# Modulated token mixer with recurrence, convolutions, window pooling and final norm

A Trainium2 kernel in Tile, and a series of changes to it. Each change is traced through the code, then its result is given.

The kernel normalizes and modulates 2048 tokens in four blocks of 512, keeps the transposed activations as high and low F32R parts in `hb`, and projects them per 128-channel quarter with three matmul passes. Groups a to d then run a bidirectional gated recurrence, a short gated convolution, a 31-tap convolution with layer norm and pointwise product, and a windowed mean over a 32 by 64 grid, in the order listed in `JOBS`. Results pass through DRAM tiles, are multiplied by SiLU gates into `cat_d`, and the last loop applies `w_out`, the residual and the final norm to 16 row tiles. TensorE accumulates in one-bank PSUM tiles from the pools `pm`, `pa` and `pg`, while ScalarE and VectorE evacuate them. Tile generates the semaphores, and tiles of one tag take turns in that tag's `bufs` slots, in the order of their first writes.

## The inputs

The reference program's inputs, by name, type and shape:

~~~text
x: float32 [1, 2048, 1024]
c: float32 [1, 1024]
ctx: float32 [1, 256, 1024]
c_ctx: float32 [1024]
mod_w: float32 [1, 1024, 3072]
mod_b: float32 [1, 3072]
norm_g: float32 [1, 1024]
w_in: float32 [1, 1024, 5632]
w_out: float32 [1, 2048, 1024]
a_conv: float32 [1, 2, 4, 512]
a_wr: float32 [1, 2, 8, 64, 64]
a_br: float32 [1, 2, 512]
a_wi: float32 [1, 2, 8, 64, 64]
a_bi: float32 [1, 2, 512]
a_lam: float32 [1, 2, 512]
b_conv: float32 [1, 3, 512]
c_conv: float32 [1, 31, 512]
c_ln_g: float32 [1, 512]
c_ln_b: float32 [1, 512]
c_pw: float32 [1, 512, 512]
c_pw_b: float32 [1, 512]
d_w: float32 [1, 4, 128, 128]
d_b: float32 [1, 4, 128]
d_scale: float32 [1, 512]
final_g: float32 [1024]
~~~

## The kernel

This version passes the check below.

~~~python
from contextlib import ExitStack
import concourse.bass as bass
import concourse.tile as tile
from concourse import mybir
from concourse.masks import make_identity
from concourse._compat import with_exitstack
F32 = mybir.dt.float32
F32R = mybir.dt.float32r
AF = mybir.ActivationFunctionType
ALU = mybir.AluOpType
MUL, ADD, SUB = ALU.mult, ALU.add, ALU.subtract
P = 128
T = 2048
D = 1024
TC = 256
W = 512
NK = D // P
NQ = W // P
NB = T // 512
GW = 64
GR = T // GW
WINS = (2, 4, 8, 16)
RG_C = 8.0
RMS_EPS = 1e-6
LN_EPS = 1e-5
R_C, R_CK, R_MODB, R_NG, R_ACONV, R_BR, R_BI, R_LAM, R_BCONV, R_CCONV = 0, 2, 4, 10, 12, 20, 22, 24, 26, 29
R_LNG, R_LNB, R_PWB, R_DB, R_DSC, R_ALL = 60, 61, 62, 63, 64, 65
R_EARLY = 12
URGENT = 1000000
JOBS = (
    "X0 Y0 c0 G6 B0 G1 G5 A0 D1 b0 G3 G0 C1 B1 A1 G7 G2 C2 c1 c2 G4 A2 C3 b1 B2 D0 D2 c3 A3 d0 D3 B3 a0 "
    "F2 d1 F0 a1 b2 F3 F1 a2 b3 d2"
)
VA, ZA, BB, BC, BV, ZB, CA, CG, ZC, DV, ZD = range(11)
@with_exitstack
def flow_backbone_kernel(
    ctx: ExitStack, tc: tile.TileContext, x, c, ctx_in, c_ctx, mod_w, mod_b, norm_g, w_in, w_out,
    a_conv, a_wr, a_br, a_wi, a_bi, a_lam, b_conv, c_conv, c_ln_g, c_ln_b, c_pw, c_pw_b,
    d_w, d_b, d_scale, final_g, inv_cnt, out,
):
    nc = tc.nc
    PSUM = bass.MemoryType.PSUM
    const = ctx.enter_context(tc.tile_pool(name="const", bufs=1))
    big = ctx.enter_context(tc.tile_pool(name="big", bufs=4))
    mid = ctx.enter_context(tc.tile_pool(name="mid", bufs=3))
    wst_p = ctx.enter_context(tc.tile_pool(name="wst", bufs=2))
    wp = ctx.enter_context(tc.tile_pool(name="wp", bufs=3))
    lru_p = ctx.enter_context(tc.tile_pool(name="lru", bufs=4))
    acc_p = ctx.enter_context(tc.tile_pool(name="acc", bufs=1))
    zp = ctx.enter_context(tc.tile_pool(name="zp", bufs=3))
    bp = ctx.enter_context(tc.tile_pool(name="bp", bufs=2))
    sm = ctx.enter_context(tc.tile_pool(name="sm", bufs=2))
    dram = ctx.enter_context(tc.tile_pool(name="dram", bufs=1, space=bass.MemoryType.DRAM))
    pm = ctx.enter_context(tc.tile_pool(name="pm", bufs=4, space=PSUM))
    pa = ctx.enter_context(tc.tile_pool(name="pa", bufs=2, space=PSUM))
    pg = ctx.enter_context(tc.tile_pool(name="pg", bufs=2, space=PSUM))
    def l4(name, dt=F32, shape=(P, 1024)):
        return lru_p.tile(list(shape), dt, tag="l4", name=name)
    def z2(name, shape=(P, 512)):
        return zp.tile(list(shape), F32, tag="z2", name=name)
    def b2(name):
        return bp.tile([P, 512], F32, tag="b2", name=name)
    def mid_t(name, shape, dt=F32):
        return mid.tile(list(shape), dt, tag="mid", name=name)
    def main_ps(name):
        return pm.tile([P, 512], F32, tag="pm", name=name)
    def aux_ps(name):
        return pa.tile([P, 512], F32, tag="pa", name=name)
    def gate_ps(name):
        return pg.tile([P, 512], F32, tag="pg", name=name)
    def follow(later, earlier, reason):
        dep = mybir.DependencyInfo(mybir.DependencyClass.NoSync, mybir.DependencyReason.DATA)
        tc.add_manual_dep(later.ins, earlier.ins.name, dep, reason=reason)
    def split(hi, lo, src, sub=None):
        nc.scalar.activation(hi, src, AF.Copy)
        (sub or nc.vector).tensor_tensor(lo, src, hi.bitcast(F32), op=SUB)
    rows1 = z2("rows1", shape=(R_EARLY, W))
    for eng, r, n, src in (
        (nc.scalar, R_C, 2, c.rearrange("b (h w) -> (b h) w", w=W)),
        (nc.scalar, R_CK, 2, c_ctx.rearrange("(h w) -> h w", w=W)),
        (nc.gpsimd, R_MODB, 6, mod_b.rearrange("l (h w) -> (l h) w", w=W)),
        (nc.gpsimd, R_NG, 2, norm_g.rearrange("l (h w) -> (l h) w", w=W)),
    ):
        with tc.high_priority(offset=3 * URGENT):
            eng.dma_start(rows1[r : r + n, :], src)
    modw_t = [big.tile([P, NK, D], F32, tag="big", name=f"modw{part}") for part in range(2)]
    def load_modw(kk):
        for part in (1, 0):
            e = part * D + 256 * kk
            nc.sync.dma_start(
                modw_t[part][:, :, 256 * kk : 256 * kk + 256],
                mod_w[0, :, e : e + 256].rearrange("(k p) e -> p k e", p=P),
            )
    xs = [[l4(f"xt{i}") for i in range(4)]]
    def load_x(b):
        for i in range(4):
            nc.sync.dma_start(xs[b][i], x[0, (4 * b + i) * P : (4 * b + i + 1) * P, :])
    with tc.high_priority(offset=2 * URGENT):
        load_modw(0)
        load_x(0)
        for kk in range(1, 4):
            load_modw(kk)
    ident = const.tile([P, P], F32, name="ident")
    with tc.high_priority(offset=3 * URGENT):
        make_identity(nc, ident)
    onesm = const.tile([P, P], F32R, name="onesm")
    nc.scalar.activation(onesm, ident, AF.Copy, bias=1.0 / W, scale=0.0)
    fixed = const.tile([P, 4], F32, name="fixed")
    ones2, eps_rms, eps_ln = fixed[:, 0:2], fixed[:, 2:3], fixed[:, 3:4]
    for t, v in ((ones2, 1.0), (eps_rms, RMS_EPS), (eps_ln, LN_EPS)):
        nc.vector.memset(t, v)
    pt = const.tile([P, NQ, R_ALL], F32, name="pt")
    def par(r, q):
        return pt[:, q, r : r + 1]
    def transpose_rows(rows, r0, n):
        ps = aux_ps("pps")
        for q in range(NQ):
            nc.tensor.transpose(ps[:, q * P : q * P + n], rows[:, q * P : (q + 1) * P], ident[:n, :n])
        nc.vector.tensor_copy(pt[:, :, r0 : r0 + n], ps.rearrange("p (q n) -> p q n", n=P)[:, :, :n])
    with tc.high_priority(offset=3 * URGENT):
        transpose_rows(rows1, 0, R_EARLY)
    sc = const.tile([P, NK, 2], F32, name="sc")
    schl = const.tile([P, NK, 4], F32R, name="schl")
    pick = const.tile([4, 2], F32, name="pick")
    nc.vector.tensor_tensor(pick, ident[:4, 0:2], ident[:4, 2:4], op=ADD)
    modw_hl = big.tile([P, 2, 2, NK, 256], F32R, tag="big", name="modwhl")
    gk = const.tile([P, NK], F32, name="gk")
    mb = const.tile([P, 24], F32, name="mb")
    with tc.high_priority(offset=3 * URGENT):
        for w in range(2):
            r = R_C + 2 * w
            nc.scalar.activation(sc[:, :, w].rearrange("p (h q) -> p q h", q=NQ), pt[:, :, r : r + 2], AF.Silu)
        split(schl[:, :, 0:2], schl[:, :, 2:4], sc)
    nc.vector.tensor_copy(gk.rearrange("p (h q) -> p q h", q=NQ), pt[:, :, R_NG : R_NG + 2])
    nc.vector.tensor_copy(mb.rearrange("p (h q) -> p q h", q=NQ), pt[:, :, R_MODB : R_MODB + 6])
    mod = const.tile([P, 3, NK, 2], F32, name="mod")
    smul = const.tile([P, NK, 2], F32, name="smul")
    def mod_products(which, w, acc):
        nc.vector.tensor_scalar(acc, w(0), sc[:, 0, which : which + 1], None, op0=MUL)
        for k in range(1, NK):
            nc.vector.scalar_tensor_tensor(acc, w(k), sc[:, k, which : which + 1], acc, op0=MUL, op1=ADD)
    def mod_sums(part, e0, n, which, acc):
        ps = aux_ps("modps")
        for e in range(n):
            nc.tensor.matmul(ps[:, 2 * e : 2 * e + 2], lhsT=acc[:, e * P : (e + 1) * P], rhs=ones2, start=True, stop=True)
        m = part * NK + e0
        nc.vector.tensor_tensor(mod[:, part, e0 : e0 + n, which], ps[:, : 2 * n : 2], mb[:, m : m + n], op=ADD)
    def mod_scale(s, which):
        return nc.vector.scalar_tensor_tensor(smul[:, s, which], mod[:, 1, s, which], 1.0, gk[:, s], op0=ADD, op1=MUL)
    mod_end = [None]
    def modulation_pair(kk):
        cols = slice(256 * kk, 256 * kk + 256)
        ps = aux_ps("modps")[:4, :]
        for part in (1, 0):
            for h in range(2):
                ks = slice(4 * h, 4 * h + 4)
                hi, lo = (modw_hl[:, part, i, ks] for i in range(2))
                split(hi, lo, modw_t[part][:, ks, cols])
                for n, t in enumerate((hi, lo)):
                    for k in range(4):
                        nc.tensor.matmul(
                            ps[:, 256 * part : 256 * part + 256], lhsT=schl[:, 4 * h + k, :], rhs=t[:, k, :],
                            start=(h == 0 and n == 0 and k == 0), stop=(h == 1 and n == 1 and k == 3),
                        )
        row = b2("modrow")[:4, :]
        nc.vector.tensor_copy(row, ps)
        pt2 = aux_ps("modpt")
        for e in range(4):
            nc.tensor.matmul(pt2[:, 2 * e : 2 * e + 2], lhsT=row[:, e * P : (e + 1) * P], rhs=pick, start=True, stop=True)
        e0 = 2 * kk
        for part in (1, 0):
            nc.vector.tensor_tensor(
                mod[:, part, e0 : e0 + 2], pt2[:, 4 * part : 4 * part + 4].rearrange("p (k w) -> p k w", w=2),
                mb[:, part * NK + e0 : part * NK + e0 + 2].unsqueeze(2).broadcast_to([P, 2, 2]), op=ADD,
            )
        for w in range(2):
            mod_end[0] = mod_scale(slice(2 * kk, 2 * kk + 2), w)
    def mod_tile(part, e, which, acc, ws):
        n = NK // len(ws)
        for i, t in enumerate(ws):
            r, col = i * n * P, part * D + e * P
            nc.sync.dma_start(t, mod_w[0, r : r + n * P, col : col + P].rearrange("(k p) e -> p k e", p=P))
        mod_products(which, lambda k: ws[k // n][:, k % n, :], acc)
    def prepare(xs, which, dst, junk, first=None):
        n = len(xs)
        ss = sm.tile([P, 2, 4], F32, tag="ss", name="ss")
        rs = sm.tile([P, 4], F32, tag="rs", name="rs")
        for i in range(n):
            for u in range(2):
                half = xs[i][:, 512 * u : 512 * (u + 1)]
                if first is None and u == 1:
                    nc.vector.scalar_tensor_tensor(junk(i, u), half, 1.0, half, op0=MUL, op1=MUL, accum_out=ss[:, u, i : i + 1])
                else:
                    nc.scalar.activation(junk(i, u), half, AF.Square, accum_out=ss[:, u, i : i + 1])
        ss = ss[:, 0, :], ss[:, 1, :]
        nc.vector.tensor_tensor(ss[0][:, :n], ss[0][:, :n], ss[1][:, :n], op=ADD)
        ss = ss[0]
        nc.scalar.activation(rs[:, :n], ss[:, :n], AF.Sqrt, bias=eps_rms, scale=1.0 / D)
        nc.vector.reciprocal(rs[:, :n], rs[:, :n])
        for i in range(n):
            scaled = nc.vector.tensor_scalar(xs[i], xs[i], rs[:, i : i + 1], None, op0=MUL)
            if first is None:
                follow(scaled, mod_end[0], "the modulation goes first")
        m = n * P
        for kk in range(NK // 2):
            if first is not None:
                with tc.high_priority(offset=URGENT):
                    first(kk)
            hi, lo = dst(kk)
            for u in range(2):
                k = 2 * kk + u
                hf = z2("hf")[:, :m]
                ps = gate_ps("xps") if u == 1 or first is not None else aux_ps("xps")
                src = ps[:, :m]
                for i in range(n):
                    nc.tensor.transpose(ps[:, i * P : (i + 1) * P], xs[i][:, k * P : (k + 1) * P], ident)
                if u == 0 and first is None:
                    nc.vector.tensor_scalar(
                        hf, src, smul[:, k, which : which + 1], mod[:, 0, k, which : which + 1], op0=MUL, op1=ADD
                    )
                else:
                    nc.scalar.activation(
                        hf, src, AF.Identity, bias=mod[:, 0, k, which : which + 1], scale=smul[:, k, which : which + 1]
                    )
                split(hi[:, u], lo[:, u], hf)
    hb = []
    def prepare_block(b, xs, first=None):
        t = big.tile([P, NK, 2, 512], F32R, tag="big", name=f"hb{b}")
        prepare(
            xs, 0, lambda kk: (t[:, 2 * kk : 2 * kk + 2, 0, :], t[:, 2 * kk : 2 * kk + 2, 1, :]),
            lambda i, u: t[:, 2 * i + u, u, :] if b > 0 else gate_ps("xsq"), first,
        )
        hb.append(t)
    def load_w(slot, q, spare=False, sub=None):
        col = slot * W + q * P
        res = []
        with tc.high_priority(offset=URGENT):
            for hf in range(2):
                ws = wst_p.tile([P, 4, P], F32, tag="wst", name="ws")
                r = hf * 512
                nc.sync.dma_start(ws, w_in[0, r : r + 512, col : col + P].rearrange("(k p) e -> p k e", p=P))
                if spare and hf == 1:
                    both = acc_p.tile([P, 2, 4, P], F32R, tag="acc", name="whl")
                    wh, wl = both[:, 0], both[:, 1]
                else:
                    wh = wp.tile([P, 4, P], F32R, tag="wh", name="wh")
                    wl = wp.tile([P, 4, P], F32R, tag="wl", name="wl")
                split(wh, wl, ws, sub)
                res.append((wh, wl))
        return res
    def passes(w, k):
        wh, wl = w[k // 4]
        return ((wh[:, k % 4, :], 0), (wh[:, k % 4, :], 1), (wl[:, k % 4, :], 0))
    def project(slot, q, evac):
        w = load_w(slot, q)
        for pr in range(2):
            ps = [main_ps(f"ps{slot}_{q}_{2 * pr + u}") for u in range(2)]
            for k in range(NK):
                for n, (wk, part) in enumerate(passes(w, k)):
                    for u in range(2):
                        nc.tensor.matmul(
                            ps[u], lhsT=wk, rhs=hb[2 * pr + u][:, k, part, :],
                            start=(k == 0 and n == 0), stop=(k == NK - 1 and n == 2),
                        )
            with tc.high_priority(offset=URGENT):
                for u in range(2):
                    evac(2 * pr + u, ps[u])
    def project_two(jobs, before=lambda b: None):
        ws = [load_w(slot, q, j == 1, nc.gpsimd if len(hb) == 1 else None) for j, (slot, q, _) in enumerate(jobs)]
        for b in range(NB):
            before(b)
            for j, (slot, q, evac) in enumerate(jobs):
                ps = main_ps(f"ps{slot}_{q}_{b}")
                for k in range(NK):
                    for n, (wk, part) in enumerate(passes(ws[j], k)):
                        nc.tensor.matmul(
                            ps, lhsT=wk, rhs=hb[b][:, k, part, :],
                            start=(k == 0 and n == 0), stop=(k == NK - 1 and n == 2),
                        )
                with tc.high_priority(offset=URGENT):
                    evac(b, ps)
    st = const.tile([P, NQ, 2], F32, name="st")
    def gate_weights(q):
        gw = bp.tile([P, 4, P], F32, tag="b2", name="gw")
        nc.gpsimd.memset(gw, 0.0)
        for g, src in enumerate((a_wr, a_wi)):
            for hh in range(2):
                s = slice(hh * 64, hh * 64 + 64)
                nc.sync.dma_start(
                    gw[s, :, s].rearrange("p (n g) o -> p n g o", g=2)[:, :, g, :],
                    src[0, :, 2 * q + hh].rearrange("n i o -> i n o"),
                )
        return gw
    def split_gate_weights(q):
        gh = sm.tile([P, 4, P], F32R, tag="gwh", name="gwh", bufs=1)
        gl = sm.tile([P, 4, P], F32R, tag="gwl", name="gwl", bufs=1)
        split(gh, gl, gate_weights(q))
        return gh, gl
    last_act = [None]
    def lru_block(v, base, n, q, d, gw, init, tile4):
        w0 = R_ACONV + 4 * d
        o = base if d == 0 else base + 3
        xc = tile4("xc")
        nc.vector.tensor_scalar(xc, v[:, o : o + n], par(w0, q), None, op0=MUL)
        for k in range(1, 4):
            nc.vector.scalar_tensor_tensor(xc, v[:, o + k : o + k + n], par(w0 + k, q), xc, op0=MUL, op1=ADD)
        if n == TC:
            terms = ((gw, xc),)
        else:
            xh, xl = tile4("xh", F32R), tile4("xl", F32R)
            split(xh, xl, xc)
            terms = ((gw[0], xh), (gw[0], xl), (gw[1], xh))
        sig = []
        for g, bias in ((1, R_BI + d), (0, R_BR + d)):
            pss = []
            for u in range(0, n, 512):
                m = min(512, n - u)
                ps = gate_ps("gps")[:, :m]
                for i, (w, xx) in enumerate(terms):
                    nc.tensor.matmul(
                        ps, lhsT=w[:, 2 * d + g, :], rhs=xx[:, u : u + m], start=(i == 0), stop=(i == len(terms) - 1)
                    )
                pss.append((u, m, ps))
            dst = tile4("gate")
            for u, m, ps in pss:
                nc.scalar.activation(dst[:, u : u + m], ps, AF.Sigmoid, bias=par(bias, q))
            sig.append(dst)
        ig, r = sig
        a = tile4("a")
        nc.scalar.activation(a, r, AF.Exp, scale=nsp8[:, q, d : d + 1])
        nc.scalar.activation(r, r, AF.Tanh, scale=sp8[:, q, d : d + 1])
        nc.vector.tensor_tensor(ig, ig, xc, op=MUL)
        nc.scalar.activation(xc, a, AF.Square)
        nc.vector.scalar_tensor_tensor(xc, xc, 1.0, r, op0=ADD, op1=MUL)
        last_act[0] = nc.scalar.activation(xc, xc, AF.Sqrt)
        nc.vector.tensor_tensor(ig, ig, xc, op=MUL)
        if d == 0:
            nc.vector.tensor_tensor_scan(xc, a, ig, init, op0=MUL, op1=ADD)
        else:
            nc.vector.tensor_tensor_scan(xc[:, ::-1], a[:, ::-1], ig[:, ::-1], init, op0=MUL, op1=ADD)
        return xc
    def dram_t(name):
        return [dram.tile([P, 1024], F32, name=f"{name}_{pr}", tag=f"{name}_{pr}") for pr in range(2)]
    y_d = {(g, q): dram_t(f"y{g}{q}") for g in "abcd" for q in range(NQ)}
    dv_d = [dram_t(f"dv{q}") for q in range(NQ)]
    u_d = [dram_t(f"u{q}") for q in range(NQ)]
    cat_d = [dram.tile([P, 4, 16, P], F32, name=f"cat{b}", tag=f"cat{b}") for b in range(NB)]
    def to_cat(b, ch, y):
        nc.gpsimd.dma_start(cat_d[b][:, :, ch, :], y.rearrange("p (i t) -> p i t", t=P))
    def gated(g, q):
        ch = 4 * "abcd".index(g) + q
        def one(b, ps):
            sz = z2("sz")
            nc.scalar.activation(sz, ps, AF.Silu)
            if g == "c":
                nc.gpsimd.dma_start(y_d[g, q][b // 2][:, 512 * (b % 2) : 512 * (b % 2 + 1)], sz)
                return
            yt = z2("yt")
            nc.sync.dma_start(yt, y_d[g, q][b // 2][:, 512 * (b % 2) : 512 * (b % 2 + 1)])
            nc.vector.tensor_tensor(sz, sz, yt, op=MUL)
            to_cat(b, ch, sz)
        return one
    def c_slots(q):
        v = mid_t("vc", (P, T + 30))
        nc.gpsimd.memset(v[:, 0:15], 0.0)
        nc.gpsimd.memset(v[:, T + 15 : T + 30], 0.0)
        def ev_g(b, ps):
            nc.scalar.activation(v[:, 15 + 512 * b : 15 + 512 * (b + 1)], ps, AF.Sigmoid)
        def ev_a(b, ps):
            s = v[:, 15 + 512 * b : 15 + 512 * (b + 1)]
            nc.vector.tensor_tensor(s, ps, s, op=MUL)
        return v, ev_g, ev_a
    def c_conv31(v, q):
        for pr in range(2):
            o = 1024 * pr
            acc = acc_p.tile([P, 1024], F32, tag="acc", name="cacc")
            nc.vector.tensor_scalar(acc, v[:, o : o + 1024], par(R_CCONV, q), None, op0=MUL)
            for k in range(1, 31):
                nc.vector.scalar_tensor_tensor(acc, v[:, o + k : o + k + 1024], par(R_CCONV + k, q), acc, op0=MUL, op1=ADD)
            nc.gpsimd.dma_start(u_d[q][pr], acc)
    def group_c(q):
        v, ev_g, ev_a = c_slots(q)
        project(CG, q, ev_g)
        project(CA, q, ev_a)
        c_conv31(v, q)
    with tc.high_priority(offset=URGENT):
        prepare_block(0, xs[0], modulation_pair)
    def mid_pair():
        xm = [mid_t(f"xm{i}", (P, 2, D)) for i in range(2)]
        return [xm[i // 2][:, i % 2, :] for i in range(4)]
    xs.append(mid_pair())
    load_x(1)
    xs.append([l4(f"xt{i}") for i in range(4)])
    load_x(2)
    xs.append(mid_pair())
    load_x(3)
    def next_block(b):
        if b > 0:
            with tc.high_priority(offset=URGENT):
                prepare_block(b, xs[b])
    v0, ev_g, ev_a = c_slots(0)
    project_two([(CG, 0, ev_g), (CA, 0, ev_a)], next_block)
    rows2 = z2("rows2", shape=(R_ALL - R_EARLY, W))
    for r, n, src in (
        (R_ACONV, 8, a_conv.rearrange("l n k w -> (l n k) w")), (R_BR, 2, a_br.rearrange("l n w -> (l n) w")),
        (R_BI, 2, a_bi.rearrange("l n w -> (l n) w")), (R_LAM, 2, a_lam.rearrange("l n w -> (l n) w")),
        (R_BCONV, 3, b_conv.rearrange("l k w -> (l k) w")), (R_CCONV, 31, c_conv.rearrange("l k w -> (l k) w")),
        (R_LNG, 1, c_ln_g), (R_LNB, 1, c_ln_b), (R_PWB, 1, c_pw_b), (R_DB, 1, d_b.rearrange("l g w -> l (g w)")),
        (R_DSC, 1, d_scale),
    ):
        nc.sync.dma_start(rows2[r - R_EARLY : r - R_EARLY + n, :], src)
    transpose_rows(rows2, R_EARLY, R_ALL - R_EARLY)
    lam = pt[:, :, R_LAM : R_LAM + 2]
    sp8 = const.tile([P, NQ, 2], F32, name="sp8")
    nsp8 = const.tile([P, NQ, 2], F32, name="nsp8")
    softplus = const.tile([P, 3, NQ, 2], F32, name="softplus")
    l1, l2, l3 = (softplus[:, i] for i in range(3))
    nc.scalar.activation(l1, lam, AF.Abs)
    nc.scalar.activation(l1, l1, AF.Exp, scale=-1.0)
    nc.vector.tensor_scalar(l2, l1, 2.0, None, op0=ADD)
    nc.vector.reciprocal(l2, l2)
    nc.vector.tensor_tensor(l1, l1, l2, op=MUL)
    nc.vector.tensor_tensor(l2, l1, l1, op=MUL)
    nc.vector.memset(l3, 1.0 / 19.0)
    for n in (17, 15, 13, 11, 9, 7, 5, 3, 1):
        nc.vector.tensor_tensor(l3, l3, l2, op=MUL)
        nc.vector.tensor_scalar(l3, l3, 1.0 / n, None, op0=ADD)
    nc.vector.tensor_tensor(l3, l3, l1, op=MUL)
    nc.vector.tensor_scalar(l2, lam, -1.0, 0.0, op0=MUL, op1=ALU.max)
    nc.vector.scalar_tensor_tensor(l3, l3, 2.0, l2, op0=MUL, op1=ADD)
    nc.vector.tensor_scalar(sp8, l3, RG_C, None, op0=MUL)
    nc.vector.tensor_scalar(nsp8, l3, -RG_C, None, op0=MUL)
    def context():
        def ctx_tiles():
            t = l4("lctx", shape=(P, 4, TC))
            it = iter(range(4))
            return lambda name: t[:, next(it), :]
        ct = [l4(f"ct{i}") for i in range(2)]
        for i in range(2):
            nc.sync.dma_start(ct[i], ctx_in[0, i * P : (i + 1) * P, :])
        hc = [mid_t(f"hc{i}", (P, 4, 2, TC), F32R) for i in range(2)]
        def dst(kk):
            t = hc[kk // 2][:, 2 * (kk % 2) : 2 * (kk % 2) + 2]
            return t[:, :, 0, :], t[:, :, 1, :]
        with tc.high_priority(offset=URGENT):
            prepare(ct, 1, dst, lambda i, u: gate_ps("xsq"))
        vx = []
        for q in range(NQ):
            w = load_w(VA, q)
            if q % 2 == 0:
                vx.append(l4("vctx", shape=(P, 2, 6 + TC)))
                nc.gpsimd.memset(vx[-1], 0.0)
            ps = aux_ps("psc")[:, :TC]
            for k in range(NK):
                for n, (wk, part) in enumerate(passes(w, k)):
                    nc.tensor.matmul(
                        ps, lhsT=wk, rhs=hc[k // 4][:, k % 4, part, :],
                        start=(k == 0 and n == 0), stop=(k == NK - 1 and n == 2),
                    )
            with tc.high_priority(offset=URGENT):
                nc.scalar.activation(vx[-1][:, q % 2, 3 : 3 + TC], ps, AF.Copy)
        for q in range(NQ):
            gw = gate_weights(q)
            for d in range(2):
                y = lru_block(vx[q // 2][:, q % 2, :], 0, TC, q, d, gw, 0.0, ctx_tiles())
                nc.vector.tensor_copy(st[:, q, d : d + 1], y[:, TC - 1 : TC] if d == 0 else y[:, 0:1])
    def group_a(q):
        v = mid_t("va", (P, T + 6))
        nc.gpsimd.memset(v[:, 0:3], 0.0)
        nc.gpsimd.memset(v[:, T + 3 : T + 6], 0.0)
        def evac(b, ps):
            nc.scalar.activation(v[:, 3 + 512 * b : 3 + 512 * (b + 1)], ps, AF.Copy)
        project(VA, q, evac)
        gw = split_gate_weights(q)
        last = const.tile([P, 1], F32, name=f"lastf{q}")
        lastb = const.tile([P, 1], F32, name=f"lastb{q}")
        for pr in range(2):
            y = lru_block(v, 1024 * pr, 1024, q, 0, gw, st[:, q, 0:1] if pr == 0 else last, l4)
            if pr == 0:
                nc.vector.tensor_copy(last, y[:, 1023:1024])
            nc.gpsimd.dma_start(y_d["a", q][pr], y)
        for pr in (1, 0):
            y = lru_block(v, 1024 * pr, 1024, q, 1, gw, st[:, q, 1:2] if pr == 1 else lastb, l4)
            if pr == 1:
                nc.vector.tensor_copy(lastb, y[:, 0:1])
            for u in range(2):
                s = slice(512 * u, 512 * (u + 1))
                yf = b2("yf2")
                nc.sync.dma_start(yf, y_d["a", q][pr][:, s])
                nc.vector.tensor_tensor(yf, y[:, s], yf, op=ADD)
                nc.gpsimd.dma_start(y_d["a", q][pr][:, s], yf)
    def group_b(q):
        v = mid_t("vb", (P, T + 2))
        nc.gpsimd.memset(v[:, 0:1], 0.0)
        nc.gpsimd.memset(v[:, T + 1 : T + 2], 0.0)
        def ev_c(b, ps):
            nc.scalar.activation(v[:, 1 + 512 * b : 1 + 512 * (b + 1)], ps, AF.Copy)
        def ev_v(b, ps):
            s = v[:, 1 + 512 * b : 1 + 512 * (b + 1)]
            nc.vector.tensor_tensor(s, ps, s, op=MUL)
        def ev_b(b, ps):
            o = 512 * b
            cv = z2("cvb")
            nc.vector.tensor_scalar(cv, v[:, o : o + 512], par(R_BCONV, q), None, op0=MUL)
            for k in (1, 2):
                nc.vector.scalar_tensor_tensor(cv, v[:, o + k : o + k + 512], par(R_BCONV + k, q), cv, op0=MUL, op1=ADD)
            nc.vector.tensor_tensor(cv, ps, cv, op=MUL)
            nc.gpsimd.dma_start(y_d["b", q][b // 2][:, 512 * (b % 2) : 512 * (b % 2 + 1)], cv)
        project(BC, q, ev_c)
        project(BV, q, ev_v)
        project(BB, q, ev_b)
    def group_d(q):
        h = WINS[q] // 2
        g = mid_t("gd", (P, GR, GW))
        gf = g.rearrange("p r c -> p (r c)")
        def evac(b, ps):
            s = slice(512 * b, 512 * (b + 1))
            nc.scalar.activation(gf[:, s], ps, AF.Copy)
            if b % 2 == 1:
                s = slice(512 * (b - 1), 512 * (b + 1))
                nc.gpsimd.dma_start(dv_d[q][b // 2], gf[:, s])
        project(DV, q, evac)
        dw = sm.tile([P, P], F32, tag="dw", name="dw")
        nc.gpsimd.dma_start(dw, d_w[0, q])
        for rows, n in ((False, GW), (True, GR)):
            def along(t):
                return t.rearrange("p r c -> p c r") if rows else t
            t = along(g)
            if h > 1:
                pre = acc_p.tile([P, h - 1, GW] if rows else [P, GR, h - 1], F32, tag="acc", name="pre")
                pv = along(pre)
                nc.vector.tensor_copy(pv, t[:, :, 0 : h - 1])
                k = 1
                while k < h - 1:
                    rv = pv[:, :, ::-1]
                    nc.vector.tensor_tensor(rv[:, :, 0 : h - 1 - k], rv[:, :, 0 : h - 1 - k], rv[:, :, k : h - 1], op=ADD)
                    k *= 2
            k = 1
            while k < h:
                nc.vector.tensor_tensor(t[:, :, 0 : n - k], t[:, :, 0 : n - k], t[:, :, k:n], op=ADD)
                k *= 2
            rv = t[:, :, ::-1]
            nc.vector.tensor_tensor(rv[:, :, 0 : n - h], rv[:, :, 0 : n - h], rv[:, :, h:n], op=ADD)
            if h > 1:
                nc.vector.tensor_tensor(t[:, :, 1:h], t[:, :, 1:h], pv, op=ADD)
        dbs = sm.tile([P, 1], F32, tag="dbs", name="dbs")
        nc.vector.tensor_tensor(dbs, par(R_DB, q), par(R_DSC, q), op=MUL)
        for b in range(NB):
            o, s = 512 * (b % 2), gf[:, 512 * b : 512 * (b + 1)]
            ic = b2("ic")
            nc.sync.dma_start(ic, inv_cnt[q : q + 1, 512 * b : 512 * (b + 1)].broadcast_to([P, 512]))
            nc.vector.tensor_tensor(s, s, ic, op=MUL)
            dv = b2("dvr")
            nc.sync.dma_start(dv, dv_d[q][b // 2][:, o : o + 512])
            nc.vector.tensor_tensor(s, s, dv, op=SUB)
            ps = gate_ps("dps")
            nc.tensor.matmul(ps, lhsT=dw, rhs=s, start=True, stop=True)
            nc.scalar.activation(s, ps, AF.Identity, bias=dbs, scale=par(R_DSC, q))
            nc.gpsimd.dma_start(y_d["d", q][b // 2][:, o : o + 512], s)
    pw = []
    def finish_c(b):
        if not pw:
            for i in range(NQ):
                ws = wst_p.tile([P, W], F32, tag="wst", name="pws")
                load = nc.scalar.dma_start(ws, c_pw[0, i * P : (i + 1) * P, :])
                follow(load, last_act[0], "the tiles of the recurrence are free after its last block")
                t = l4("pw", F32R, (P, 2, W))
                nc.scalar.activation(t[:, 0, :], ws, AF.Copy)
                nc.vector.tensor_tensor(t[:, 1, :], ws, t[:, 0, :].bitcast(F32), op=SUB)
                pw.append(t)
        if True:
            o = 512 * (b % 2)
            u = mid_t("uc", (P, NQ, 512))
            uf = u.rearrange("p q t -> p (q t)")
            for q in range(NQ):
                nc.sync.dma_start(u[:, q, :], u_d[q][b // 2][:, o : o + 512])
            def column_mean(name, src, t):
                nc.vector.tensor_tensor(t[:, :1024], src[:, :1024], src[:, 1024:], op=ADD)
                nc.vector.tensor_tensor(t[:, :512], t[:, :512], t[:, 512:1024], op=ADD)
                hl = acc_p.tile([P, 2, 512], F32R, tag="acc", name="hl")
                split(hl[:, 0, :], hl[:, 1, :], t[:, :512])
                ps = aux_ps(name)
                for i in range(2):
                    nc.tensor.matmul(ps, lhsT=onesm, rhs=hl[:, i, :], start=(i == 0), stop=(i == 1))
                return ps
            s = mid_t("us", (P, T))
            mu = column_mean("mups", uf, s)
            for q in range(NQ):
                nc.vector.tensor_tensor(u[:, q, :], u[:, q, :], mu, op=SUB)
            nc.scalar.activation(s, uf, AF.Square)
            var = column_mean("varps", s, s)
            rs = s[:, :512]
            nc.scalar.activation(rs, var, AF.Sqrt, bias=eps_ln)
            nc.vector.reciprocal(rs, rs)
            for q in range(NQ):
                nc.vector.tensor_tensor(u[:, q, :], u[:, q, :], rs, op=MUL)
                nc.scalar.activation(u[:, q, :], u[:, q, :], AF.Silu, bias=par(R_LNB, q), scale=par(R_LNG, q))
            hi = mid_t("uh", (P, NQ, 512), F32R)
            lo = mid_t("ul", (P, NQ, 512), F32R)
            for q in range(NQ):
                split(hi[:, q, :], lo[:, q, :], u[:, q, :])
            for e in range(NQ):
                ps = aux_ps("pwps")
                es = slice(e * P, (e + 1) * P)
                for q in range(NQ):
                    for n, (w, a) in enumerate(((0, hi), (0, lo), (1, hi))):
                        nc.tensor.matmul(
                            ps, lhsT=pw[q][:, w, es], rhs=a[:, q, :], start=(q == 0 and n == 0), stop=(q == NQ - 1 and n == 2)
                        )
                y, zt = u[:, e, :], b2("zt")
                nc.sync.dma_start(zt, y_d["c", e][b // 2][:, o : o + 512])
                nc.scalar.activation(y, ps, AF.Identity, bias=par(R_PWB, e))
                nc.vector.tensor_tensor(y, y, zt, op=MUL)
                to_cat(b, 8 + e, y)
    def gate_mod(e):
        acc = sm.tile([P, P], F32, tag="macc", name="macc", bufs=1)
        mod_tile(2, e, 0, acc, [b2("mws").rearrange("p (k e) -> p k e", e=P) for _ in range(2)])
        mod_sums(2, e, 1, 0, acc)
    Z = {"a": ZA, "b": ZB, "c": ZC, "d": ZD}
    def z(g, q):
        project(Z[g], q, gated(g, q))
    run = {
        "A": group_a, "B": group_b, "C": group_c, "D": group_d, "F": finish_c, "G": gate_mod,
        "X": lambda _: context(), "Y": lambda _: c_conv31(v0, 0),
    }
    todo = JOBS.split()
    for job in todo:
        q = int(job[1])
        if job[0] in "abcd":
            z(job[0], q)
        else:
            run[job[0]](q)
    gps = aux_ps("gateT")
    gcol = sm.tile([P, NK], F32, tag="gcol", name="gcol", bufs=1)
    nc.vector.tensor_copy(gcol, mod[:, 2, :, 0])
    nc.tensor.transpose(gps[:NK, :P], gcol, ident)
    grow = sm.tile([NK, P], F32, tag="grow", name="grow", bufs=1)
    nc.vector.tensor_copy(grow, gps[:NK, :P])
    gd = dram.tile([NK, P], F32, name="gd", tag="gd")
    nc.sync.dma_start(gd, grow)
    project_two([(ZD, 3, gated("d", 3)), (ZA, 3, gated("a", 3))])
    GO = (1, 2, 3, 0)
    wo = {}
    for g in GO:
        t = big.tile([P, NQ, 2, D], F32R, tag="big", name=f"wo{g}")
        for q in range(NQ):
            for hf in range(2):
                s = slice(512 * hf, 512 * (hf + 1))
                with tc.high_priority(offset=URGENT):
                    ws = b2("wos") if hf and g in (3, 0) else wst_p.tile([P, 512], F32, tag="wst", name="wos")
                    nc.sync.dma_start(ws, w_out[0, (4 * g + q) * P : (4 * g + q + 1) * P, s])
                    split(t[:, q, 0, s], t[:, q, 1, s], ws)
        wo[g] = t
    gf = mid_t("gf", (P, 2, D))
    gate, fg = gf[:, 0, :], gf[:, 1, :]
    nc.sync.dma_start(gate, gd.rearrange("k p -> (k p)").unsqueeze(0).broadcast_to([P, D]))
    nc.sync.dma_start(fg, final_g.unsqueeze(0).broadcast_to([P, D]))
    for i in range(16):
        ps = [main_ps(f"yps{i}_{u}") for u in range(2)]
        xt = l4("xo")
        nc.sync.dma_start(xt, x[0, i * P : (i + 1) * P, :])
        last = i == 15
        parts = []
        if i == 0:
            first = [mid_t(f"c{h}0", (P, 4, 4, P), F32R) for h in "hl"]
        for j, g in enumerate(GO):
            if i > 0:
                ct = z2("cto", shape=(P, 4, P))
            else:
                if j % 2 == 0:
                    ct2 = l4("cto2", shape=(P, 2, 4, P))
                ct = ct2[:, j % 2]
            nc.sync.dma_start(ct, cat_d[i // 4][:, i % 4, 4 * g : 4 * g + 4, :])
            if i == 0:
                ch, cl = first[0][:, j], first[1][:, j]
            elif last and j == 3:
                both = acc_p.tile([P, 2, 4, P], F32R, tag="acc", name="chl")
                ch, cl = both[:, 0], both[:, 1]
            else:
                ch = wp.tile([P, 4, P], F32R, tag="wh", name="ch")
                cl = wp.tile([P, 4, P], F32R, tag="wl", name="cl")
            with tc.high_priority(offset=2 * URGENT if i == 0 else URGENT):
                split(ch, cl, ct)
            parts += [
                (a[:, q, :], wo[g][:, q, part, :]) for q in range(NQ) for a, part in ((ch, 0), (ch, 1), (cl, 0))
            ]
        yt = l4("yo")
        ss = sm.tile([P, 2], F32, tag="oss", name="oss")
        rs = sm.tile([P, 1], F32, tag="ors", name="ors")
        hs = [slice(512 * u, 512 * (u + 1)) for u in range(2)]
        for us in ((0,), (1,)) if last else ((0, 1),):
            for n, (a, w) in enumerate(parts):
                for u in us:
                    nc.tensor.matmul(ps[u], lhsT=a, rhs=w[:, hs[u]], start=(n == 0), stop=(n == len(parts) - 1))
            s = slice(512 * us[0], 512 * (us[-1] + 1))
            for u in us:
                nc.vector.tensor_tensor(yt[:, hs[u]], ps[u], gate[:, hs[u]], op=MUL)
            nc.vector.tensor_tensor(xt[:, s], xt[:, s], yt[:, s], op=ADD)
            nc.scalar.activation(yt[:, s], xt[:, s], AF.Square, accum_out=ss[:, us[0] : us[0] + 1])
        if last:
            nc.vector.tensor_tensor(ss[:, 0:1], ss[:, 0:1], ss[:, 1:2], op=ADD)
        nc.scalar.activation(rs, ss[:, 0:1], AF.Sqrt, bias=eps_rms, scale=1.0 / D)
        nc.vector.reciprocal(rs, rs)
        for s in hs if last else (slice(0, D),):
            nc.vector.scalar_tensor_tensor(xt[:, s], xt[:, s], rs, fg[:, s], op0=MUL, op1=MUL)
            nc.sync.dma_start(out[0, i * P : (i + 1) * P, s], xt[:, s])
_INS = ["x", "c", "ctx", "c_ctx", "mod_w", "mod_b", "norm_g", "w_in", "w_out", "a_conv", "a_wr", "a_br", "a_wi",
        "a_bi", "a_lam", "b_conv", "c_conv", "c_ln_g", "c_ln_b", "c_pw", "c_pw_b", "d_w", "d_b", "d_scale", "final_g"]
_OUTS = [((1, T, D), "float32")]
def _inverse_counts():
    import numpy as np
    r, cidx = np.arange(GR), np.arange(GW)
    res = np.zeros((len(WINS), T), np.float32)
    for i, w in enumerate(WINS):
        nr = np.clip(r + w // 2, 0, GR) - np.clip(r - w // 2, 0, GR)
        ncl = np.clip(cidx + w // 2, 0, GW) - np.clip(cidx - w // 2, 0, GW)
        res[i] = (1.0 / (nr[:, None] * ncl[None, :])).reshape(-1)
    return res
def kernel(**inputs):
    import numpy as _np
    import concourse.bacc as _bacc
    import concourse.tile as _tile
    from concourse import mybir as _mybir
    from concourse.bass_utils import run_bass_kernel_spmd as _run
    nc = _bacc.Bacc("TRN2", target_bir_lowering=False, num_devices=1)
    arrays, args = {}, []
    named = [(n, _np.ascontiguousarray(inputs[n])) for n in _INS] + [("inv_cnt", _inverse_counts())]
    for name, a in named:
        arrays[f"in_{name}_dram"] = a
        args.append(nc.dram_tensor(f"in_{name}_dram", a.shape, _mybir.dt.from_np(a.dtype), kind="ExternalInput").ap())
    for i, (shape, dtype) in enumerate(_OUTS):
        dt = _mybir.dt.from_np(_np.dtype(dtype))
        args.append(nc.dram_tensor(f"out_{i}_dram", shape, dt, kind="ExternalOutput").ap())
    with _tile.TileContext(nc, schedule_with_timeline_sim=True) as tc:
        flow_backbone_kernel(tc, *args)
    r = _run(nc, [arrays], core_ids=[0])
    got = tuple(r.results[0][f"out_{i}_dram"] for i in range(len(_OUTS)))
    return got[0]
~~~

## The check

Each version is built for the chip and then run in the instruction-level simulator with its race detector on. The run must end, and the outputs must be finite and agree with the reference within bounds. A version can fail by a data race (a PSUM bank conflict among them), a semaphore race, a deadlock, NaN or inf, wrong values, a read of memory that it has not written, or a refusal by the build. The simulator fills memory that was never written with NaN and refuses most reads of bytes that still belong to an earlier tile. Tile gives a tile its slot at its first write; tiles of one tag take their slots in the order in which the code first writes them, while other ready work may be reordered; a deadlock over slots is found when the kernel is built.

## Change 1, to the kernel above

~~~diff
--- before.py
+++ after.py
@@ -547,12 +547,9 @@
         nc.vector.tensor_tensor(dbs, par(R_DB, q), par(R_DSC, q), op=MUL)
         for b in range(NB):
             o, s = 512 * (b % 2), gf[:, 512 * b : 512 * (b + 1)]
-            ic = b2("ic")
-            nc.sync.dma_start(ic, inv_cnt[q : q + 1, 512 * b : 512 * (b + 1)].broadcast_to([P, 512]))
-            nc.vector.tensor_tensor(s, s, ic, op=MUL)
             dv = b2("dvr")
             nc.sync.dma_start(dv, dv_d[q][b // 2][:, o : o + 512])
-            nc.vector.tensor_tensor(s, s, dv, op=SUB)
+            nc.vector.scalar_tensor_tensor(s, s, 1.0 / (4 * h * h), dv, op0=MUL, op1=SUB)
             ps = gate_ps("dps")
             nc.tensor.matmul(ps, lhsT=dw, rhs=s, start=True, stop=True)
             nc.scalar.activation(s, ps, AF.Identity, bias=dbs, scale=par(R_DSC, q))
~~~

In `group_d`, the load of `ic` from `inv_cnt` and the multiply by it go, and one `scalar_tensor_tensor` scales `s` by `1.0 / (4 * h * h)` and subtracts `dv`. Two things are to be checked: whether every position's window in the `GR` by `GW` grid holds `4 * h * h` elements, and whether the fused in-place instruction computes scaled `s` minus `dv` in that operand order.

`h = WINS[q] // 2` is 1, 2, 4 or 8 on a grid of 32 rows by 64 columns. Along an axis of length `n`, the forward loop leaves at index i the sum from i to min(i+h, n)-1. The reversed add brings in the h earlier elements only from i = h on, and below that `pre` adds only elements 0 to i-1. The window is [i-h, i+h) clipped to the grid: h elements at index 0, h+1 at n-1, and 2h only from h to n-h. For h = 8 that leaves 17 of 32 rows and 49 of 64 columns, so 833 of 2048 positions hold `4 * h * h` elements.

The fused instruction computes (`s` MUL scalar) SUB `dv`, the operand order that `mod_products` uses with ADD. Input and output `s` are the same elements one for one, so the operation itself holds.

The divisor does not. Token 0 sums h*h elements in all four quarters and gets a quarter of its mean. That error passes through `dw`, `y_d["d", q]` and `cat_d` into output row 0, and the other edge tokens are scaled wrongly too.

Verdict: it gives wrong values.

Result: the version gave wrong values.

~~~text
output 0 (1, 2048, 1024): relative error 2.376e-02 (under 2e-2 is asked for); farthest at (0, 0, 335): -0.4757924973964691 for -2.0914998054504395
~~~

## Change 2, to the kernel above

~~~diff
--- before.py
+++ after.py
@@ -281,21 +281,20 @@
                     evac(b, ps)
     st = const.tile([P, NQ, 2], F32, name="st")
     def gate_weights(q):
-        gw = bp.tile([P, 4, P], F32, tag="b2", name="gw")
-        nc.gpsimd.memset(gw, 0.0)
-        for g, src in enumerate((a_wr, a_wi)):
+        gw = bp.tile([P, 2, P], F32, tag="b2", name="gw")
+        for g, src in enumerate((a_wi, a_wr)):
             for hh in range(2):
-                s = slice(hh * 64, hh * 64 + 64)
+                o = 64 * (g ^ hh)
                 nc.sync.dma_start(
-                    gw[s, :, s].rearrange("p (n g) o -> p n g o", g=2)[:, :, g, :],
-                    src[0, :, 2 * q + hh].rearrange("n i o -> i n o"),
+                    gw[hh * 64 : hh * 64 + 64, :, o : o + 64], src[0, :, 2 * q + hh].rearrange("n i o -> i n o")
                 )
         return gw
     def split_gate_weights(q):
-        gh = sm.tile([P, 4, P], F32R, tag="gwh", name="gwh", bufs=1)
-        gl = sm.tile([P, 4, P], F32R, tag="gwl", name="gwl", bufs=1)
+        gh = sm.tile([P, 2, P], F32R, tag="gwh", name="gwh", bufs=1)
+        gl = sm.tile([P, 2, P], F32R, tag="gwl", name="gwl", bufs=1)
         split(gh, gl, gate_weights(q))
         return gh, gl
+    HALVES = (slice(0, 64), slice(64, 128))
     last_act = [None]
     def lru_block(v, base, n, q, d, gw, init, tile4):
         w0 = R_ACONV + 4 * d
@@ -305,35 +304,39 @@
         for k in range(1, 4):
             nc.vector.scalar_tensor_tensor(xc, v[:, o + k : o + k + n], par(w0 + k, q), xc, op0=MUL, op1=ADD)
         if n == TC:
-            terms = ((gw, xc),)
+            terms = [((gw, xc),)]
         else:
-            xh, xl = tile4("xh", F32R), tile4("xl", F32R)
-            split(xh, xl, xc)
-            terms = ((gw[0], xh), (gw[0], xl), (gw[1], xh))
-        sig = []
-        for g, bias in ((1, R_BI + d), (0, R_BR + d)):
-            pss = []
-            for u in range(0, n, 512):
-                m = min(512, n - u)
-                ps = gate_ps("gps")[:, :m]
-                for i, (w, xx) in enumerate(terms):
+            terms = []
+            for u in range(2):
+                hl = l4(f"xhl{u}", F32R, (P, 2, 512))
+                split(hl[:, 0], hl[:, 1], xc[:, 512 * u : 512 * (u + 1)])
+                terms.append(((gw[0], hl[:, 0]), (gw[0], hl[:, 1]), (gw[1], hl[:, 0])))
+        ig, rx = tile4("gate"), tile4("gate")
+        for u in range(0, n, 512):
+            m = min(512, n - u)
+            us = slice(u, u + m)
+            pss = [gate_ps("gps")[:, :m] for _ in range(2)]
+            for i, (w, xx) in enumerate(terms[u // 512]):
+                for hh, hs in enumerate(HALVES):
                     nc.tensor.matmul(
-                        ps, lhsT=w[:, 2 * d + g, :], rhs=xx[:, u : u + m], start=(i == 0), stop=(i == len(terms) - 1)
+                        pss[hh], lhsT=w[hs, d, :], rhs=xx[hs, :m], start=(i == 0), stop=(i == len(terms[0]) - 1)
                     )
-                pss.append((u, m, ps))
-            dst = tile4("gate")
-            for u, m, ps in pss:
-                nc.scalar.activation(dst[:, u : u + m], ps, AF.Sigmoid, bias=par(bias, q))
-            sig.append(dst)
-        ig, r = sig
+            for hh, hs in enumerate(HALVES):
+                other = HALVES[1 - hh]
+                nc.scalar.activation(ig[hs, us], pss[hh][hs], AF.Sigmoid, bias=par(R_BI + d, q)[hs])
+                nc.scalar.activation(rx[other, us], pss[hh][other], AF.Sigmoid, bias=brx[other, q, d : d + 1])
         a = tile4("a")
-        nc.scalar.activation(a, r, AF.Exp, scale=nsp8[:, q, d : d + 1])
-        nc.scalar.activation(r, r, AF.Tanh, scale=sp8[:, q, d : d + 1])
+        def of_rx(dst, func, k):
+            for hh, hs in enumerate(HALVES):
+                other = HALVES[1 - hh]
+                nc.scalar.activation(dst[hs], rx[other], func, scale=spx[other, k, q, d : d + 1])
+        of_rx(a, AF.Exp, 1)
         nc.vector.tensor_tensor(ig, ig, xc, op=MUL)
-        nc.scalar.activation(xc, a, AF.Square)
-        nc.vector.scalar_tensor_tensor(xc, xc, 1.0, r, op0=ADD, op1=MUL)
-        last_act[0] = nc.scalar.activation(xc, xc, AF.Sqrt)
-        nc.vector.tensor_tensor(ig, ig, xc, op=MUL)
+        of_rx(xc, AF.Tanh, 0)
+        nc.scalar.activation(rx, a, AF.Square)
+        nc.vector.scalar_tensor_tensor(rx, rx, 1.0, xc, op0=ADD, op1=MUL)
+        last_act[0] = nc.scalar.activation(rx, rx, AF.Sqrt)
+        nc.vector.tensor_tensor(ig, ig, rx, op=MUL)
         if d == 0:
             nc.vector.tensor_tensor_scan(xc, a, ig, init, op0=MUL, op1=ADD)
         else:
@@ -411,8 +414,8 @@
         nc.sync.dma_start(rows2[r - R_EARLY : r - R_EARLY + n, :], src)
     transpose_rows(rows2, R_EARLY, R_ALL - R_EARLY)
     lam = pt[:, :, R_LAM : R_LAM + 2]
-    sp8 = const.tile([P, NQ, 2], F32, name="sp8")
-    nsp8 = const.tile([P, NQ, 2], F32, name="nsp8")
+    spx = const.tile([P, 2, NQ, 2], F32, name="spx")
+    brx = const.tile([P, NQ, 2], F32, name="brx")
     softplus = const.tile([P, 3, NQ, 2], F32, name="softplus")
     l1, l2, l3 = (softplus[:, i] for i in range(3))
     nc.scalar.activation(l1, lam, AF.Abs)
@@ -428,8 +431,11 @@
     nc.vector.tensor_tensor(l3, l3, l1, op=MUL)
     nc.vector.tensor_scalar(l2, lam, -1.0, 0.0, op0=MUL, op1=ALU.max)
     nc.vector.scalar_tensor_tensor(l3, l3, 2.0, l2, op0=MUL, op1=ADD)
-    nc.vector.tensor_scalar(sp8, l3, RG_C, None, op0=MUL)
-    nc.vector.tensor_scalar(nsp8, l3, -RG_C, None, op0=MUL)
+    for hh, hs in enumerate(HALVES):
+        other = HALVES[1 - hh]
+        nc.scalar.activation(spx[other, 0], l3[hs], AF.Copy, scale=RG_C)
+        nc.scalar.activation(spx[other, 1], l3[hs], AF.Copy, scale=-RG_C)
+        nc.scalar.activation(brx[other], pt[hs, :, R_BR : R_BR + 2], AF.Copy)
     def context():
         def ctx_tiles():
             t = l4("lctx", shape=(P, 4, TC))
~~~

The zero-padded gate weights become packed halves, so each matmul contracts 64 partitions and yields both gates of one head, with `r` kept on the opposite half in `rx`. Two things are to be checked: whether `brx`, `spx` and `of_rx` pair each head's `r` with its own parameters and channels, and whether `rx` can get an `l4` slot while `xc`, `xhl1` and `ig` are live.

`o = 64 * (g ^ hh)` places head 0's `a_wi` in columns 0–63 and `a_wr` in 64–127, and head 1's the other way round, so `gw` is fully written without a memset. `pss[0]` carries head 0's r on partitions 64–127, `pss[1]` head 1's on 0–63, each in its own bank. `brx[other]` and `spx[other]` are filled from channels `hs`, so each r meets its own head's bias and scale. `of_rx` reads `rx[other]` and writes `dst[hs]`. The Trainium skill's SBUF page gives every operand its own start address, so this move is legal. The pairing holds.

Tag `l4` has four slots, first written by `xc`, `xhl0`, `xhl1`, `ig`. `rx` comes next, written after the six matmuls of `u = 0`, the last readers of `xhl0`, whose slot it takes. The four activations of `u = 0` then release both `pg` slots, the `u = 1` matmuls finish with `xhl1`, and `a` takes that slot. Four tiles stay live. In `context`, four `tile4` calls use the four slices of `lctx`.

Verdict: it passes the check.

Result: the version passed the check.

## Change 3, on top of change 2

~~~diff
--- before.py
+++ after.py
@@ -304,22 +304,20 @@
         for k in range(1, 4):
             nc.vector.scalar_tensor_tensor(xc, v[:, o + k : o + k + n], par(w0 + k, q), xc, op0=MUL, op1=ADD)
         if n == TC:
-            terms = [((gw, xc),)]
+            terms = ((gw, xc),)
         else:
-            terms = []
-            for u in range(2):
-                hl = l4(f"xhl{u}", F32R, (P, 2, 512))
-                split(hl[:, 0], hl[:, 1], xc[:, 512 * u : 512 * (u + 1)])
-                terms.append(((gw[0], hl[:, 0]), (gw[0], hl[:, 1]), (gw[1], hl[:, 0])))
+            xh, xl = tile4("xh", F32R), tile4("xl", F32R)
+            split(xh, xl, xc)
+            terms = ((gw[0], xh), (gw[0], xl), (gw[1], xh))
         ig, rx = tile4("gate"), tile4("gate")
         for u in range(0, n, 512):
             m = min(512, n - u)
             us = slice(u, u + m)
             pss = [gate_ps("gps")[:, :m] for _ in range(2)]
-            for i, (w, xx) in enumerate(terms[u // 512]):
+            for i, (w, xx) in enumerate(terms):
                 for hh, hs in enumerate(HALVES):
                     nc.tensor.matmul(
-                        pss[hh], lhsT=w[hs, d, :], rhs=xx[hs, :m], start=(i == 0), stop=(i == len(terms[0]) - 1)
+                        pss[hh], lhsT=w[hs, d, :], rhs=xx[hs, us], start=(i == 0), stop=(i == len(terms) - 1)
                     )
             for hh, hs in enumerate(HALVES):
                 other = HALVES[1 - hh]
~~~

The two per-half tiles `xhl0` and `xhl1` are replaced by full-width `xh` and `xl`, which the matmuls of both `u` iterations slice by `us`. Two things are to be checked: whether `xx[hs, us]` selects the right columns for both the `TC` and the 1024-column case, and whether one of the four `l4` slots can be free when `rx` is first written in the first iteration.

`us = slice(u, u + m)` is 0:256 when `n == TC`, the whole width of `xc`. With 1024 columns it is 0:512, then 512:1024 of the full-width `xh` and `xl`, the same columns the activations write in `ig` and `rx`. The column selection holds in both cases.

Tag `l4` has `bufs=4`. In a 1024-column block `xc`, `xh` and `xl` are written first, and the first Sigmoid of `u = 0` writes `ig`, which makes four. The next new tile is `rx`, written from `pss[0][other]`. `xc` and `ig` are still needed by `nc.vector.tensor_tensor(ig, ig, xc, op=MUL)`, and `xh` and `xl` by the matmuls of `u = 1`. No slot is free.

Those matmuls write two new `gps` tiles, but `pg` has `bufs=2` and both slots hold the `pss` of `u = 0`. `pss[0]` has yet to be read into `rx[64:128]`, `pss[1]` into `rx[0:64]`. So `rx` waits for `xh` or `xl`, these wait for the `u = 1` matmuls, the matmuls wait for a `pg` slot, and both `pg` slots wait for `rx`. The circle closes, and the build finds a deadlock.

Verdict: it deadlocks.

Result: the version deadlocked.

~~~text
DeadlockException: Deadlock detected!
Tile dw_5848 (needed by I-5849, InstDMACopy from kernel.py::528) is waiting for a slot of tag 'dw' (without tag= or offset=, a tile's tag is its name) of pool 'sm' (bufs=2); all of that tag's slots are held by dw_2597, dw_5683.
Tile dbs_5866 (needed by I-5867, InstTensorTensor from kernel.py::551) is waiting for a slot of tag 'dbs' (without tag= or offset=, a tile's tag is its name) of pool 'sm' (bufs=2); all of that tag's slots are held by dbs_2609, dbs_5687.
Tile gps_2297 (needed by I-2299, InstMatmult from kernel.py::319) is waiting for a slot of tag 'pg' of pool 'pg' (bufs=2); all of that tag's slots are held by gps_2285, gps_2286.
[cut]
~~~
